# A change to a kernel

A Trainium2 kernel in raw Bass. Each change is traced through the code before it is run; then its result is given, and at the end why.

## The inputs

From the reference program:

~~~python
D_MODEL = 1024
BATCH = 1
SEQ = 512
DEPTH = 1
A_HEADS = 8
A_HEAD_DIM = 64
A_WIDTH = A_HEADS * A_HEAD_DIM
IDX_HEADS = 8
IDX_DIM = 32
TOPK_MAX = 256
DSA_BLOCK = 64
S5_WIDTH = 512
S5_GROUP = 16
S5_GROUPS = S5_WIDTH // S5_GROUP
S5_STATE = 64
DT_MIN = 0.001
DT_MAX = 0.1
GLA_HEADS = 4
GLA_DK = 64
GLA_DV = 128
GLA_QK = GLA_HEADS * GLA_DK
GLA_VW = GLA_HEADS * GLA_DV
GLA_RANK = 16
GLA_TAU = 16.0
GLA_CHUNK = 64
N_BRANCH = 3
BRANCH_WIDTH = 512
D_FF = 2816
CONV_W = 3
EPS = 1e-6
IN_SPLITS = (A_WIDTH, A_WIDTH, A_WIDTH,
             IDX_HEADS * IDX_DIM, IDX_DIM, IDX_HEADS,
             S5_WIDTH,
             GLA_QK, GLA_QK, GLA_VW, GLA_VW,
             GLA_RANK,
             N_BRANCH * D_MODEL)
D_IN = sum(IN_SPLITS)
kernel_name = 'hybrid_gated_dsa_s5_gla_trunk'
~~~

The reference program's inputs, by name, type and shape:

~~~text
x: float32 [1, 512, 1024]
c: float32 [1, 1024]
mix_mod_w: float32 [1, 1024, 3072]
mix_mod_b: float32 [1, 3072]
mix_pre_g: float32 [1, 1024]
mix_post_g: float32 [1, 1024]
w_in: float32 [1, 1024, 6968]
s5_lam_re: float32 [1, 32, 64]
s5_lam_im: float32 [1, 32, 64]
s5_log_dt: float32 [1, 32]
s5_b_re: float32 [1, 32, 64, 16]
s5_b_im: float32 [1, 32, 64, 16]
s5_c_re: float32 [1, 32, 16, 64]
s5_c_im: float32 [1, 32, 16, 64]
s5_d: float32 [1, 512]
s5_w_glu: float32 [1, 512, 1024]
gla_w_gate: float32 [1, 16, 256]
gla_b_gate: float32 [1, 256]
gla_norm_g: float32 [1, 4, 128]
w_branch: float32 [1, 3, 512, 1024]
w_out: float32 [1, 1024, 1024]
ffn_mod_w: float32 [1, 1024, 3072]
ffn_mod_b: float32 [1, 3072]
ffn_pre_g: float32 [1, 1024]
ffn_post_g: float32 [1, 1024]
ffn_w_up: float32 [1, 1024, 5632]
ffn_conv_w: float32 [1, 3, 5632]
ffn_conv_b: float32 [1, 5632]
ffn_w_down: float32 [1, 2816, 1024]
~~~

## The kernel

This version passes the check below. Parts that the changes do not touch are left out, as marked.

~~~python
from contextlib import ExitStack
import math
import concourse.bass as bass
from concourse import mybir
F32 = mybir.dt.float32
F32R = mybir.dt.float32r
U32 = mybir.dt.uint32
ALU = mybir.AluOpType
ACT = mybir.ActivationFunctionType
AX = mybir.AxisListType
P = 128
T = 512
D = 1024
NT = T // P
NK = D // P
HA, DH = 8, 64
HI, DI = 8, 32
TOPK = min(256, T // 4)
BW = 512
NB = BW // P
NBR = 3
SG, SP_, SN = 32, 16, 64
GP = SG // 2
L = P // SP_
NM = T // L
GH, GDK, GDV, GC = 4, 64, 128, 64
NC = T // GC
RANK = 16
TAU = 16.0
FF = 2816
NF = FF // P
EPS = 1e-6
# ... lines 33 to 37 left out
V_MB, V_PRE, V_POST, V_C, V_SD, V_GB, V_GN, V_FMB, V_FPRE, V_FPOST = 0, 24, 32, 40, 48, 52, 54, 58, 82, 90
V_CW, V_CB, V_LR, V_LI, V_N = 98, 230, 274, 290, 306
RING = 3
SW = 256
def count_up(parts):
    at, n = {}, 0
    for name, uses in parts:
        at[name] = n
        n += uses
    return at
SLAB = count_up([("mod", 8), ("iq", 1), ("u", 2), ("q", 2), ("k", 2), ("v", 2), ("gq", 1), ("gk", 1),
# ... lines 49 to 64 stand in the diff
        self.eng, self.sem, self.n = eng, sem, 0
    def do(self, ins):
        ins.then_inc(self.sem, 1)
        self.n += 1
    def settle(self):
        self.eng.wait_ge(self.sem, self.n)
def trunk_kernel(nc, x, c, mix_mod_w, mix_mod_b, mix_pre_g, mix_post_g, w_in, s5_lam_re, s5_lam_im, s5_log_dt,
# ... lines 72 to 75 left out
    with ctx:
        def sb(name, shape, dt=F32):
            return ctx.enter_context(nc.sbuf_tensor(name, shape, dt))
        def sem(name):
            return ctx.enter_context(nc.semaphore(name))
        def sems(name, n):
            return [sem(f"{name}{i}") for i in range(n)]
        with ExitStack() as early:
# ... lines 84 to 86 left out
            ys = region(early, "ys", [P, NBR, NB, T])
            hT = region(early, "hT", [P, NK, T])
# ... lines 89 to 94 left out
            a_v = region(early, "a_v", [P, 2048])[:, :]
            mb = region(early, "mb", [P, NT, T])
            a_idx = region(early, "a_idx", [P, 2048])[:, :]
        w_lo = sb("w_lo", [P, RING, NK * SW], F32R)
        ys_lo = sb("ys_lo", [P, NBR, NB, T], F32R)
        h_lo = sb("h_lo", [P, NK, T], F32R)
        m_lo = sb("m_lo", [P, NK, T], F32R)
        m_hi = sb("m_hi", [P, NK, T], F32R)
        fmod_slab = sb("fmod_slab", [P, NK, SW])
        ys_hi0 = sb("ys_hi0", [P, NB, T], F32R)
# ... lines 105 to 108 left out
        ys_hi1 = sb("ys_hi1", [P, NB, T], F32R)
        ys_hi2 = sb("ys_hi2", [P, NB, T], F32R)
        h_hi = sb("h_hi", [P, NK, T], F32R)
        ys_hi = (ys_hi0, ys_hi1, ys_hi2)
# ... lines 113 to 115 left out
        vT = sb("vT", [P, V_N])
        ident = sb("ident", [P, P])
        wide = sb("wide", [P, (L - 1) * SP_ + P])
        mean = sb("mean", [P, P])
        chunkmask = sb("chunkmask", [P, P])
        csil = sb("csil", [P, NK])
        mod = sb("mod", [P, 24])
        fmod = sb("fmod", [P, 24])
# ... lines 124 to 128 left out
        stat = sb("stat", [P, 64])
        amax = sb("amax", [P, NT, HA])
# ... lines 131 to 137 left out
        gemv = sb("gemv", [P, 2, SW])
        bank = [ctx.enter_context(nc.psum_tensor(f"bank{i}", [P, 512], F32)) for i in range(8)]
        x_keep = nc.dram_tensor("x_keep", (P, NK, T), F32).ap()
# ... lines 141 to 170 left out
        gq, gk, cum, e1 = (tiles(a_w1[:, 1024 * i:1024 * i + 1024], 2) for i in range(4))
        e2, e3 = (tiles(a_w1t[:, 1024 * i:1024 * i + 1024], 2) for i in range(2))
        ktok = a_w1t[:, 2048:3072].rearrange("p (a d) -> p a d", a=NT)
        tail = tiles(a_w1t[:, 3072:4096], 2)
        gv, sr, og = tiles(a_ub, NT), tiles(a_w2, GH), tiles(a_u, NT)
        sprev = ys[:, 2].rearrange("p a t -> p (a t)").rearrange("p (a c e) -> p a c e", a=2, c=NC)
        gatt = a_tmp.rearrange("p (h t q) -> p h t q", h=GH, t=NT)
        keep, osq = a_s5[:, 0:512], a_s5[:, 512:1024]
        logit, prob = tiles(a_idx[:, 0:1024], 2), tiles(a_wk[:, 0:1024], 2)
# ... lines 180 to 185 stand in the diff
        cb, gl = tiles(a_k, 4), tiles(a_v[:, 0:1024], 2)
        xo = arena[:, 0:NT * D].rearrange("p (t d) -> p t d", t=NT)
        slab_in = sems("slab_in", RING)
        slab_used = sem("slab_used")
# ... lines 190 to 200 stand in the diff
        acc_out = sems("acc_out", 4)
        side_done = sem("side_done")
        side_out = sems("side_out", 3)
        slow_done = sem("slow_done")
        slow_out = sem("slow_out")
        vstep, astep, gstep = sem("vstep"), sem("astep"), sem("gstep")
        x_in, vec_in, c_in, b_in, dt_in, small_in = (sem(n) for n in (
            "x_in", "vec_in", "c_in", "b_in", "dt_in", "small_in"))
        x_kept, x_back, u_store, ub_in, y_store, y_in, out_st = (sem(n) for n in (
# ... lines 210 to 225 left out
        p_ready = sem("p_ready")
        r_sig = sem("r_sig")
        f_abs, f_exp, f_cum, f_tail = sem("f_abs"), sem("f_exp"), sem("f_cum"), sem("f_tail")
        g_zero, g_dec, g_k = sem("g_zero"), sem("g_dec"), sem("g_k")
        carried = sem("carried")
        o_sum, o_root, o_inv, o_norm = sem("o_sum"), sem("o_root"), sem("o_inv"), sem("o_norm")
# ... lines 232 to 236 left out
        def acc(n):
            return bank[n % 4]
        def side(n):
            return bank[4 + n % 3]
        slow = bank[7]
        def acc_read(eng, n):
            eng.wait_ge(acc_done, n + 1)
        def acc_copied(eng, n):
            eng.wait_ge(acc_out[n % 4], n // 4 + 1)
        def side_read(eng, n):
            eng.wait_ge(side_done, n + 1)
        def side_copied(eng, n):
            eng.wait_ge(side_out[n % 3], n // 3 + 1)
        def slow_read(eng, n):
            eng.wait_ge(slow_done, n + 1)
# ... lines 252 to 259 left out
        def rows(w):
            return w.rearrange("(k p) n -> p k n", p=P)
# ... lines 262 to 264 left out
        def o_part(b):
            return og[:, 2 * (b // 2):2 * (b // 2) + 2, :].rearrange("p t (h d e) -> p t d h e", h=2, d=2)[:, :, b % 2]
        @block.sync
        def _(sp):
            def load(s, view, src):
                if s >= RING:
                    sp.wait_ge(slab_used, s - RING + 1)
                sp.dma_start(view, src).then_inc(slab_in[s % RING], 16)
# ... lines 273 to 279 left out
            slabs("mod", mix_mod_w[0], 0, 8)
            slabs("iq", win, C_IQ, 1)
            slabs("u", win, C_U, 2)
            slabs("q", win, C_AQ, 2)
            slabs("k", win, C_AK, 2)
            half_slabs("v", win, C_AV)
            slabs("gq", win, C_GQ, 1)
            slabs("gk", win, C_GK, 1)
            half_slabs("gv", win, C_GV)
# ... lines 289 to 296 stand in the diff
                    jj, i = step // NBR, step % NBR
                    for m, (w, kt, col) in enumerate(((win, NK, C_GL + D * i), (w_branch[0, i], NB, 0))):
                        s = SLAB["merge"] + 2 * step + m
                        sp.wait_ge(slab_used, it * 12 + (s - RING + 1 - 12))
                        sp.dma_start(slab_k(s)[:, 0:kt, :], rows(w[:, bass.ds(it * (2 * SW) + (col + SW * (jj - 2)), SW)])
                                     ).then_inc(slab_in[s % RING], 16)
                    sp.wait_ge(fmod_used, it * 6 + (step - 5))
                    sp.dma_start(fmod_slab[:, :, :], rows(ffn_mod_w[0][:, bass.ds(it * (6 * SW) + SW * (step - 6), SW)])
                                 ).then_inc(fmod_in, 16)
            slabs("out", w_out[0], 0, 4)
            up = ffn_w_up[0]
            with sp.Fori(0, 3) as it:
                for m in range(6):
                    s, half, pair = SLAB["up"] + m, m % 2, m // 2
                    at = sp.snap(it * (3 * SW) + (FF * half + SW * pair))
                    free = sp.snap(it * 6 + (s - RING + 1))
                    sp.wait_ge(slab_used, free)
                    sp.dma_start(slab_k(s), rows(up[:, bass.ds(at, SW)])).then_inc(slab_in[s % RING], 16)
            for m in range(18, 22):
                s, col = SLAB["up"] + m, FF * (m % 2) + SW * (m // 2)
# ... lines 317 to 320 left out
            for n in range(8):
                acc_copied(sp, ACC["xo"] + n)
                tok, col = slice(P * (n % NT), P * (n % NT) + P), slice(BW * (n // NT), BW * (n // NT) + BW)
# ... lines 324 to 326 left out
        def _(pool):
# ... lines 328 to 385 left out
            for b in range(4):
                side_copied(pool, SIDE["y"] + b)
            for j in range(L):
                pool.dma_start(y_dram[:, :, j, :].rearrange("g p m -> p g m"),
                               yblk[SP_ * j:SP_ * j + SP_, :, :]).then_inc(y_store, 16)
            pool.wait_ge(y_store, 16 * L)
            pool.dma_start(yback, y_dram.rearrange("(a g) p j m -> (g p) a (j m)", a=NB)).then_inc(y_in, 16)
            pool.memset(a_tmp, 0.0).then_inc(g_zero, 1)
            pool.memset(sprev[:, :, 0, :], 0.0).then_inc(g_zero, 1)
# ... lines 395 to 420 stand in the diff
                pool.tensor_copy(dst[s], cols[:, :, :, 2 * s:2 * s + 2]).then_inc(taps, 1)
            with pool.Fori(1, 3) as it:
                for s in range(3):
                    n = ACC["up"] + 4 * s - 9
                    pool.wait_ge(acc_out[n % 4], it * 3 + (n // 4 + 1))
                    pool.tensor_copy(dst[s], cols[:, :, :, bass.ds(it * 6 + 2 * s, 2)]).then_inc(taps, 1)
            for s in range(2):
                acc_copied(pool, ACC["up"] + 4 * (6 + s) + 3)
                pool.tensor_copy(dst[s], cols[:, :, :, 18 + 2 * s:20 + 2 * s]).then_inc(taps, 1)
        @block.scalar
        def _(act):
            st = Steps(act, astep)
            def copy(dst, src, signal, scale=1.0):
                act.activation(dst, src, ACT.Copy, scale=scale).then_inc(signal, 1)
            def acc_copy(n, dst, src=None, scale=1.0):
                acc_read(act, n)
                copy(dst, acc(n)[:, :] if src is None else src, acc_out[n % 4], scale)
            def side_copy(n, dst, src=None, scale=1.0):
                side_read(act, n)
                copy(dst, side(n)[:, :] if src is None else src, side_out[n % 3], scale)
            def squares(k, src, norm, signal):
                if k >= 2:
                    act.wait_ge(sq_used, (NK - 1) * norm + k - 1)
                act.activation(sq[:, k % 2], src, ACT.Square).then_inc(signal, 1)
            def root(name):
# ... lines 446 to 448 left out
            for v, n in ((mix_mod_b, 24), (mix_pre_g, 8), (mix_post_g, 8), (c, 8), (s5_d, 4), (gla_b_gate, 2),
                         (gla_norm_g, 4), (ffn_mod_b, 24), (ffn_pre_g, 8), (ffn_post_g, 8)):
                src = v[0] if n != 4 or v.shape[-1] != GDV else v[0].rearrange("a b -> (a b)")
# ... lines 452 to 467 left out
            for d in range(2):
                part = slice(SN * d, SN * d + SN)
# ... lines 470 to 542 left out
            for a in range(GH):
                acc_read(act, ACC["gr"] + a)
                act.activation(sr[:, a], acc(ACC["gr"] + a)[:, :], ACT.Sigmoid).then_inc(r_sig, 1)
            for a in range(2):
                n = SIDE["z"] + a
                side_read(act, n)
                act.activation(e1[:, a], side(n)[:, :], ACT.Abs, bias=vT[:, V_GB + a:V_GB + a + 1]).then_inc(f_abs, 1)
            act.wait_ge(f_abs, 2)
            act.activation(e1, e1, ACT.Exp, scale=-1.0).then_inc(f_exp, 1)
            act.wait_ge(f_exp, 1)
            act.activation(e1, e1, ACT.Ln, bias=1.0).then_inc(f_exp, 1)
            for a in range(NB):
                n = ACC["glu"] + 2 * a + 1
                acc_read(act, n)
                if a >= 2:
# ... lines 558 to 568 stand in the diff
                    w = P * (tt + 1)
                    side_copied(act, s_use(i))
                    if i >= 2:
                        side_read(act, pt_use(i - 2))
                    act.activation(prob[:, i % 2, 0:w], logit[:, i % 2, 0:w], ACT.Exp, scale=-1.0,
                                   bias=amax[:, tt, h:h + 1], accum_out=asum[:, tt, h:h + 1]).then_inc(p_ready, 1)
# ... lines 575 to 602 stand in the diff
                    for q in range(2):
                        n = ACC["merge"] + 4 * step + q
                        act.wait_ge(acc_done, it * 24 + (n + 1))
                        act.wait_ge(acc_out[(n - 2) % 4], it * 6 + ((n - 2) // 4 + 1))
                        act.activation(msig[:, q], acc(n)[:, :], ACT.Sigmoid).then_inc(acc_out[n % 4], 1)
                    s = SLAB["merge"] + 2 * step + 2
                    top(s, 12, it)
                    top(s + 1, 12, it, NB)
            act.wait_ge(slab_in[(s + 1) % RING], 16 * ((SLAB["out"] + 1) // RING + 1))
            act.activation(w_hi[:, 1, NB * SW:], ring[:, (s + 1) % RING, NB * SW:], ACT.Copy).then_inc(half_top, 1)
# ... lines 613 to 683 left out
        def _(dve):
# ... lines 685 to 700 left out
            def modulate(part, slab, count, signal, it=0, per=0):
                for k in range(NK):
                    if k == 0:
                        ts(part, slab[:, 0, :], csil[:, 0:1], None, ALU.mult).then_inc(signal, 1)
                    else:
                        dve.wait_ge(signal, it * per + (count + k))
                        stt(part, slab[:, k, :], csil[:, k:k + 1], part, ALU.mult, ALU.add).then_inc(signal, 1)
# ... lines 708 to 725 left out
            S = [sc[:, i, :] for i in range(28)]
# ... lines 727 to 876 left out
            for a in range(NB):
                stt(yback[:, a], tiles(a_u, NB)[:, a], vT[:, V_SD + a:V_SD + a + 1], yback[:, a],
                    ALU.mult, ALU.add).then_inc(yd_ready, 1)
            for a in range(GH):
                n = ACC["gr"] + a
                dve.wait_ge(r_sig, a + 1)
                tt_(sr[:, a], sr[:, a], acc(n)[:, :], ALU.mult).then_inc(acc_out[n % 4], 1)
            for a in range(2):
# ... lines 885 to 887 left out
                ts(cum[:, a], side(n)[:, :], vT[:, V_GB + a:V_GB + a + 1], 0.0, ALU.add, ALU.min
                   ).then_inc(side_out[n % 3], 1)
# ... lines 890 to 895 left out
            for a in range(2):
                dve.tensor_tensor_scan(cum[:, a], keep, cum[:, a], 0.0, ALU.mult, ALU.add).then_inc(f_cum, 1)
            dve.wait_ge(f_cum, 2)
            cc = cum.rearrange("p a t -> p (a t)").rearrange("p (c t) -> p c t", t=GC)
            tt_(tail.rearrange("p a t -> p (a t)").rearrange("p (c t) -> p c t", t=GC),
                cc[:, :, GC - 1:GC].broadcast_to([P, 2 * NC, GC]), cc, ALU.subtract).then_inc(f_tail, 1)
            for a in range(NB):
                n = ACC["glu"] + 2 * a
                acc_copied(dve, n + 1)
# ... lines 905 to 917 stand in the diff
                if i >= 2 and (i - 2) % HA == HA - 1:
                    tt = (i - 2) // HA
                    dve.wait_ge(p_ready, HA * (tt + 1))
                    st.do(dve.reciprocal(asum[:, tt], asum[:, tt]))
                    st.settle()
# ... lines 923 to 986 stand in the diff
                    dve.wait_ge(fmod_in, it * 96 + 16 * (step + 1))
                    n = SIDE["fmod"] + step
                    dve.wait_ge(side_out[(n - 2) % 3], it * 2 + ((n - 2) // 3 + 1))
                    modulate(gemv[:, step % 2], fmod_slab, NK * step, gemv_k, it, 6 * NK)
                    for q in range(2):
                        n = ACC["merge"] + 4 * step + q
                        m = merged[:, bass.ds(it * 4 + (2 * jj + q), 1), :].squeeze(1)
                        dve.wait_ge(acc_done, it * 24 + (n + 3))
                        dve.wait_ge(acc_out[n % 4], it * 6 + (n // 4 + 1))
                        dst = m if i == 0 else mtmp
                        tt_(dst, acc(n + 2)[:, :], msig[:, q], ALU.mult).then_inc(acc_out[(n + 2) % 4], 1)
                        dve.wait_ge(acc_out[(n + 2) % 4], it * 6 + ((n + 2) // 4 + 1))
                        if i:
                            tt_(m, m, mtmp, ALU.add).then_inc(merge_sum, 1)
                            dve.wait_ge(merge_sum, it * 8 + (4 * jj + 2 * (i - 1) + q + 1))
                        if i == 2:
                            hi, lo = (x[:, bass.ds(it * 4 + (2 * jj + q), 1), :].squeeze(1) for x in (m_hi, m_lo))
                            dve.tensor_copy(hi, m).then_inc(m_split, 1)
                            dve.wait_ge(m_split, it * 8 + (4 * jj + 2 * q + 1))
                            tt_(lo, m, hi.bitcast(F32), ALU.subtract).then_inc(m_split, 1)
                        s = SLAB["merge"] + 2 * step + 2 + q
                        rest(s, 12, it, NB if q else NK)
                    n = SIDE["fmod"] + step
                    dve.wait_ge(side_done, it * 6 + (n + 1))
                    stt(fmod[:, bass.ds(it * 12 + 2 * step, 2)], side(n)[:, 0:2], float(D),
                        vT[:, bass.ds(it * 12 + (V_FMB + 2 * step), 2)], ALU.mult, ALU.add).then_inc(side_out[n % 3], 1)
            dve.wait_ge(half_top, 1)
            s = SLAB["out"] + 1
            tt_(w_lo[:, s % RING, NB * SW:], ring[:, s % RING, NB * SW:], w_hi[:, 1, NB * SW:].bitcast(F32), ALU.subtract
# ... lines 1016 to 1027 stand in the diff
                side_copied(dve, SIDE["fmod"] + step)
            st.do(tt_(fpost[:, :], fmod[:, 16:24], vT[:, V_FPOST:V_FPOST + NK], ALU.mult))
            stt(fpre[:, :], fmod[:, 8:16], 1.0, vT[:, V_FPRE:V_FPRE + NK], ALU.add, ALU.mult).then_inc(fmod_ready, 1)
            def residual(factor, signal):
                base = st.n
                for k in range(NK + 2):
                    if k < NK:
# ... lines 1035 to 1042 left out
            tt_(post[:, :], mod[:, 16:24], vT[:, V_POST:V_POST + NK], ALU.mult).then_inc(side_out[SIDE["modg"] % 3], 1)
            side_copied(dve, SIDE["modg"])
            inverse_rms(1, SLOW["rms1"])
            dve.wait_ge(x_back, 16)
# ... lines 1047 to 1051 left out
            for k in range(NK):
                tt_(hT[:, k], x1[:, k], rb, ALU.mult).then_inc(hx, 1)
# ... lines 1054 to 1105 left out
        def _(pe):
            def mm(dst, w, moving, start, stop, signal=None, **kw):
                ins = pe.matmul(dst, w, moving, start=start, stop=stop, **kw)
                if signal is not None:
                    ins.then_inc(signal, 1)
            def take(s):
                pe.wait_ge(slab_in[s % RING], 16 * (s // RING + 1))
            def acc_free(n):
                if n >= 4:
                    acc_copied(pe, n - 4)
            def side_free(n):
                if n >= 3:
                    side_copied(pe, n - 3)
# ... lines 1119 to 1123 left out
            def split_tile(n, s, q, moving, kt=NK, ready=None):
                for k in range(kt):
                    if ready is not None:
                        pe.wait_ge(ready, k + 1)
                    for i, (wp, mp) in enumerate(PARTS):
                        w = (w_hi[:, split_no(s) % 2], w_lo[:, s % RING])[wp].rearrange("p (k n) -> p k n", n=SW)
                        first, last = k == i == 0, k == kt - 1 and i == 2
                        mm(acc(n)[:, :], w[:, k, P * q:P * q + P], moving[mp][:, k], first, last,
                           acc_done if last else slab_used if first and q == 0 else None)
# ... lines 1133 to 1149 left out
            def modulate(use, j, part, signal, last):
                for q in range(2):
                    mm(side(use)[:, 2 * j + q:2 * j + q + 1], part[:, P * q:P * q + P], mean[:, 0:1], True, True,
                       side_done if last and q else signal if last or q else None)
# ... lines 1154 to 1224 left out
            for d in range(2):
                n, part = SIDE["lag"] + d, slice(SN * d, SN * d + SN)
# ... lines 1227 to 1238 left out
            for hf in range(2):
                for cc in range(2):
                    n = SIDE["state"] + 2 * hf + cc
                    side_free(n)
                    for g in range(16 * hf, 16 * hf + 16):
                        part = slice(SN * (g % 2), SN * (g % 2) + SN)
                        col = NM * (g // 2 % 8)
# ... lines 1246 to 1252 left out
            for b in range(4):
                n = SIDE["y"] + b
                side_free(n)
                part = slice(SN * (b % 2), SN * (b % 2) + SN)
# ... lines 1257 to 1263 left out
            token_tiles("gv")
# ... lines 1265 to 1270 left out
            for half in range(2):
                take(SLAB["glu"] + half)
            pe.wait_ge(g_ready, NB)
            for a in range(NB):
                for half in range(2):
                    n, s = ACC["glu"] + 2 * a + half, SLAB["glu"] + half
                    acc_free(n)
                    for k in range(NB):
# ... lines 1279 to 1284 stand in the diff
                    part, w = slice(DH * (h % 2), DH * (h % 2) + DH), P * (tt + 1)
                    side_free(n)
                    mm(side(n)[:, 0:w], q_sb[part, h // 2, P * tt:P * tt + P], k_sb[part, h // 2, 0:w], True, True,
                       side_done)
                if 1 <= i <= NT * HA:
                    n = pt_use(i - 1)
                    side_free(n)
                    pe.wait_ge(p_ready, i)
                    for j in range((i - 1) // HA + 1):
                        ins = pe.transpose(side(n)[:, P * j:P * j + P], prob[:, (i - 1) % 2, P * j:P * j + P],
                                           ident[:, :])
                    ins.then_inc(side_done, 1)
                if i >= 2:
                    tt, h = (i - 2) // HA, (i - 2) % HA
                    if h == 0:
                        slow_copied(pe, SLOW["pv"] + tt - 1)
                    side_copied(pe, pt_use(i - 2))
                    for j in range(tt + 1):
# ... lines 1303 to 1308 stand in the diff
                slow_copied(pe, SLOW["pv"] + tt)
# ... lines 1310 to 1381 stand in the diff
                    for q in range(2):
                        mm(side(n)[:, q:q + 1], gemv[:, step % 2, P * q:P * q + P], mean[:, 0:1], True, True,
                           side_done if q else fmod_used)
            pe.wait_ge(m_split, 2 * NK)
            for k in range(NK + 1):
                if k < NK:
                    s = SLAB["out"] + k // 2
# ... lines 1389 to 1399 left out
                if k in (3, 5, 7, 8):
# ... lines 1401 to 1403 left out
                    pe.wait_ge(gemv_k, NK * (12 + j + 1))
# ... lines 1405 to 1427 left out
            for j in range(NF // 2):
# ... lines 1429 to 1431 left out
                for kk in range(2):
                    tok = slice(T * kk, T * kk + T)
# ... lines 1434 to 1477 left out
~~~

## The check

Each version is built for the chip and then run in the instruction-level simulator with its race detector on. The run must end, and the outputs must be finite and agree with the reference within bounds. A version can fail by a data race, a semaphore race, a deadlock, NaN or inf, wrong values, a read of memory that it has not written, or a refusal by the build. The simulator fills memory that was never written with NaN and refuses most reads of bytes that still belong to an earlier tile.

## Change 1, to the kernel above

~~~diff
--- before.py
+++ after.py
@@ -49,16 +49,24 @@
                  ("gv", 2), ("gr", 2), ("glu", 2), ("merge", 24), ("out", 4), ("up", 22), ("down", 11), ("end", 0)])
 PARTS = ((0, 0), (0, 1), (1, 0))
 ACC = count_up([("x", NK), ("iq", 2), ("ik", 1), ("lr", 1), ("iw", 1), ("u", 4), ("q", 4), ("k", 4), ("v", 4),
-                ("gq", 2), ("gk", 2), ("gv", 4), ("gr", 4), ("glu", 8), ("merge", 48), ("out", 8), ("up", 44),
+                ("gq", 2), ("gk", 2), ("gv", 4), ("gr", 4), ("glu", 8), ("kt", 2), ("gatt", 4), ("kv", 4), ("o", 4), ("ot", 4), ("merge", 48), ("out", 8), ("up", 44),
                 ("down", 4), ("xo", 8)])
 SIDE = count_up([("vec", 1), ("mod", 1), ("ctr", 2), ("dots", 24), ("w1", 8), ("lag", 2), ("shift", 8), ("state", 4),
-                 ("y", 4), ("z", 2), ("att", 64), ("ya", 4), ("kt", 2), ("kv", 4), ("gatt", 4),
-                 ("o", 4), ("ot", 4), ("fmod", 12), ("modg", 1), ("down", 3)])
+                 ("y", 4), ("z", 2), ("att", 64), ("ya", 4), ("fmod", 12), ("modg", 1), ("down", 3)])
 SLOW = count_up([("rms0", 1), ("pv", 4), ("rms1", 1), ("rms2", 1), ("down", 1), ("rms3", 1)])
 def s_use(i):
     return SIDE["att"] + max(2 * i - 1, 0)
 def pt_use(i):
     return SIDE["att"] + min(2 * i + 2, 2 * NT * HA - 1)
+PE_GLA = {3: ("kt", 0), 4: ("kt", 1), 6: ("gatt", 0), 7: ("gatt", 1), 8: ("gatt", 2), 9: ("gatt", 3), 11: ("kv", 0),
+          12: ("kv", 1), 20: ("o", 0), 21: ("o", 1), 22: ("o", 2), 23: ("o", 3), 28: ("ot", 0), 29: ("ot", 1),
+          30: ("ot", 2), 31: ("ot", 3)}
+ACT_GLA = {0: ("decay", 0), 4: ("kt", 0), 5: ("kt", 1), 21: ("o", 0), 22: ("o", 1), 23: ("o", 2), 24: ("o", 3),
+           25: ("root", 0)}
+DVE_GLA = {1: ("decay", 0), 8: ("gatt", 0), 9: ("gatt", 1), 10: ("gatt", 2), 11: ("gatt", 3), 12: ("kv", 0),
+           13: ("kv", 1), 14: ("kv", 2), 15: ("kv", 3), 16: ("kv", 4), 17: ("kv", 5), 18: ("kv", 6), 21: ("sum", 0),
+           22: ("sum", 1), 23: ("sum", 2), 24: ("sum", 3), 25: ("inverse", 0), 26: ("norm", 0), 27: ("norm", 1),
+           29: ("out", 0), 30: ("out", 1), 31: ("out", 2), 32: ("out", 3)}
 DOWN_ORDER = (7, 0, 1, 2, 3, 4, 5, 6)
 class Steps:
     def __init__(self, eng, sem):
@@ -180,6 +188,7 @@
         probT = tiles(a_s5[:, 1536:2560], 2)
         ytok = tiles(a_ph, NT)
         merged, x1 = tiles(a_w1, NK), a_w1t[:, 0:4096].rearrange("p (k t) -> p k t", k=NK)
+        modg_slab = a_v.rearrange("p (k n) -> p k n", k=NK)
         msig, mtmp = tiles(a_wk[:, 0:1024], 2), a_wk[:, 1024:1536]
         yT = ys[:, 0:2].rearrange("p b a t -> p (b a) t")
         ff = tiles(arena[:, 0:NF * T], NF)
@@ -190,11 +199,11 @@
         w_top, w_ready = sem("w_top"), sem("w_ready")
         half_top, half_ready = sem("half_top"), sem("half_ready")
         h_top, h_split = sem("h_top"), sem("h_split")
-        y2_top, y2_ready = sem("y2_top"), sem("y2_ready")
+        y_top, y_split = sem("y_top"), sem("y_split")
         m_split = sem("m_split")
         h2_top, h2_ready = sem("h2_top"), sem("h2_ready")
         ff_top, ff_split = sem("ff_top"), sem("ff_split")
-        fmod_in, modg_in = sem("fmod_in"), sem("modg_in")
+        fmod_in, modg_in = sem("fmod_in"), sems("modg_in", 2)
         fmod_used = sem("fmod_used")
         mod_k, gemv_k = sem("mod_k"), sem("gemv_k")
         acc_done = sem("acc_done")
@@ -289,8 +298,7 @@
             slabs("gr", win, C_GR, 2)
             for j in range(2):
                 load(SLAB["glu"] + j, slab_k(SLAB["glu"] + j, BW), rows(s5_w_glu[0][:, BW * j:BW * j + BW]))
-            for n in range(SIDE["o"], SIDE["o"] + 4):
-                side_read(sp, n)
+            acc_read(sp, ACC["o"] + 3)
             sp.sem_inc(fmod_used, 1)
             with sp.Fori(1, 3) as it:
                 for step in range(6):
@@ -395,26 +403,27 @@
             st.do(pool.memset(keep, 1.0))
             st.settle()
             pool.memset(keep.rearrange("p (c t) -> p c t", c=NC)[:, :, 0:1], 0.0).then_inc(g_zero, 1)
-            acc_read(pool, ACC["gr"] + GH - 1)
+            acc_copied(pool, ACC["ot"])
+            pool.dma_start(x1, x_keep).then_inc(x_back, 16)
             side_copied(pool, s_use(NT * HA - 1))
-            pool.wait_ge(p_ready, NT * HA)
-            parts = [(hT, h_hi, h_lo), (ys[:, 0], ys_hi0, ys_lo[:, 0]), (ys[:, 1], ys_hi1, ys_lo[:, 1])]
-            for i, (src, hi, lo) in enumerate(parts):
-                if i == 1:
+            slow_read(pool, SLOW["pv"] + NT - 1)
+            for i in range(NBR):
+                if i == 0:
                     for tt in range(NT):
                         side_copied(pool, SIDE["ya"] + tt)
+                if i == 1:
+                    acc_copied(pool, ACC["glu"] + 6)
                 if i == 2:
-                    acc_copied(pool, ACC["glu"] + 6)
-                pool.tensor_copy(hi[:, :, :], src[:, :, :] if i == 0 else src).then_inc(h_top, 1)
-                pool.wait_ge(h_top, i + 1)
-                pool.tensor_tensor(lo[:, :, :] if i == 0 else lo, src[:, :, :] if i == 0 else src,
-                                   hi[:, :, :].bitcast(F32), ALU.subtract).then_inc(h_split, 1)
-            side_copied(pool, SIDE["ot"])
-            pool.dma_start(x1, x_keep).then_inc(x_back, 16)
+                    for h in range(GH):
+                        acc_copied(pool, ACC["ot"] + h)
+                pool.tensor_copy(ys_hi[i][:, :, :], ys[:, i]).then_inc(y_top, 1)
+                pool.wait_ge(y_top, i + 1)
+                pool.tensor_tensor(ys_lo[:, i], ys[:, i], ys_hi[i][:, :, :].bitcast(F32), ALU.subtract
+                                   ).then_inc(y_split, 1)
             for j in range(4):
-                pool.wait_ge(fmod_used, 12 + j + 1)
-                pool.dma_start(fmod_slab[:, :, :], rows(mix_mod_w[0][:, 2 * D + SW * j:2 * D + SW * j + SW])
-                               ).then_inc(modg_in, 16)
+                pool.wait_ge(fmod_used, max(13, 12 + j))
+                pool.dma_start((fmod_slab[:, :, :], modg_slab)[j % 2], rows(mix_mod_w[0][:, 2 * D + SW * j:2 * D + SW * j + SW])
+                               ).then_inc(modg_in[j % 2], 16)
             cols = vT[:, V_CW:V_CW + 8 * NF].rearrange("p (j h n) -> p j h n", j=4, h=2)
             dst = [cs[:, s].rearrange("p j (h n) -> p j h n", h=2) for s in range(3)]
             for s in range(3):
@@ -558,11 +567,26 @@
                     acc_copied(act, n - 5)
                 act.activation(msig[:, a % 2], acc(n)[:, :], ACT.Sigmoid).then_inc(acc_out[n % 4], 1)
             acc_copied(act, ACC["glu"] + 6)
-            act.wait_ge(f_cum, 2)
-            act.activation(e1, cum, ACT.Exp, scale=1.0 / TAU).then_inc(g_dec, 1)
-            act.activation(e2, cum, ACT.Exp, scale=-1.0 / TAU).then_inc(g_dec, 1)
-            act.wait_ge(f_tail, 1)
-            act.activation(e3, tail, ACT.Exp, scale=1.0 / TAU).then_inc(g_dec, 1)
+            def gla(part, b):
+                if part == "decay":
+                    act.wait_ge(f_cum, 2)
+                    act.activation(e1, cum, ACT.Exp, scale=1.0 / TAU).then_inc(g_dec, 1)
+                    act.activation(e2, cum, ACT.Exp, scale=-1.0 / TAU).then_inc(g_dec, 1)
+                    act.wait_ge(f_tail, 1)
+                    act.activation(e3, tail, ACT.Exp, scale=1.0 / TAU).then_inc(g_dec, 1)
+                elif part == "kt":
+                    n = ACC["kt"] + b
+                    acc_copy(n, ktok[:, :, P * b:P * b + P], acc(n)[:, :].rearrange("p (t d) -> p t d", t=NT))
+                elif part == "o":
+                    n = ACC["o"] + b
+                    acc_read(act, n)
+                    st.do(act.activation(o_part(b), acc(n)[:, :].rearrange("p (t h e) -> p t h e", t=2, h=2), ACT.Copy))
+                    if b:
+                        act.wait_ge(o_sum, b)
+                    act.activation(osq, acc(n)[:, :], ACT.Square).then_inc(acc_out[n % 4], 1)
+                else:
+                    act.wait_ge(o_sum, NT + 1)
+                    act.activation(stat[:, 16:32], stat[:, 16:32], ACT.Sqrt).then_inc(o_root, 1)
             for i in range(NT * HA + 1):
                 if i < NT * HA:
                     tt, h = i // HA, i % HA
@@ -575,28 +599,21 @@
                 if i >= 1:
                     n, w = pt_use(i - 1), P * ((i - 1) // HA + 1)
                     side_copy(n, probT[:, (i - 1) % 2, 0:w], side(n)[:, 0:w])
+                if i in ACT_GLA:
+                    gla(*ACT_GLA[i])
             for tt in range(NT):
                 n = SIDE["ya"] + tt
                 side_copy(n, ys[:, 0, :, P * tt:P * tt + P], side(n)[:, :].rearrange("p (a q) -> p a q", a=NB))
-            for a in range(2):
-                n = SIDE["kt"] + a
-                side_copy(n, ktok[:, :, P * a:P * a + P], side(n)[:, :].rearrange("p (t d) -> p t d", t=NT))
-            for b in range(4):
-                n = SIDE["o"] + b
-                side_read(act, n)
-                st.do(act.activation(o_part(b), side(n)[:, :].rearrange("p (t h e) -> p t h e", t=2, h=2), ACT.Copy))
-                if b:
-                    act.wait_ge(o_sum, b)
-                act.activation(osq, side(n)[:, :], ACT.Square).then_inc(side_out[n % 3], 1)
-            act.wait_ge(o_sum, NT + 1)
-            act.activation(stat[:, 16:32], stat[:, 16:32], ACT.Sqrt).then_inc(o_root, 1)
             def top(s, per=0, it=0, kt=NK):
                 act.wait_ge(slab_in[s % RING], it * (16 * per // RING) + 16 * (s // RING + 1))
                 if split_no(s) >= 2:
                     act.wait_ge(slab_used, it * per + (s - 1))
                 act.activation(w_hi[:, split_no(s) % 2, 0:kt * SW], ring[:, s % RING, 0:kt * SW], ACT.Copy
                                ).then_inc(w_top, 1)
+            side_copied(act, s_use(NT * HA - 1))
             top(SLAB["merge"])
+            for k in range(NK):
+                copy(h_hi[:, k], hT[:, k], h_top)
             top(SLAB["merge"] + 1, kt=NB)
             with act.Fori(0, 2) as it:
                 for step in range(6):
@@ -905,13 +922,53 @@
                 tt_(ys[:, 1, a].rearrange("p (m j) -> p j m", j=L),
                     acc(n)[:, :].rearrange("p (j m) -> p j m", j=L),
                     msig[:, a % 2].rearrange("p (j m) -> p j m", j=L), ALU.mult).then_inc(acc_out[n % 4], 1)
-            dve.wait_ge(g_dec, 3)
-            for a in range(2):
-                acc_copied(dve, ACC["gq"] + a)
-                acc_copied(dve, ACC["gk"] + a)
-            stt(gq, gq, GDK ** -0.5, e1, ALU.mult, ALU.mult).then_inc(g_k, 1)
-            tt_(e2, gk, e2, ALU.mult).then_inc(g_k, 1)
-            tt_(e3, gk, e3, ALU.mult).then_inc(g_k, 1)
+            def gla(part, b):
+                if part == "decay":
+                    dve.wait_ge(g_dec, 3)
+                    for a in range(2):
+                        acc_copied(dve, ACC["gq"] + a)
+                        acc_copied(dve, ACC["gk"] + a)
+                    stt(gq, gq, GDK ** -0.5, e1, ALU.mult, ALU.mult).then_inc(g_k, 1)
+                    tt_(e2, gk, e2, ALU.mult).then_inc(g_k, 1)
+                    tt_(e3, gk, e3, ALU.mult).then_inc(g_k, 1)
+                elif part == "gatt":
+                    n = ACC["gatt"] + b
+                    acc_read(dve, n)
+                    dve.copy_predicated(gatt[:, b], chunkmask[:, :].bitcast(U32).unsqueeze(1).broadcast_to([P, NT, P]),
+                                        acc(n)[:, :].rearrange("p (t q) -> p t q", t=NT)).then_inc(acc_out[n % 4], 1)
+                elif part == "kv":
+                    for pr in range(2):
+                        n, cl = ACC["kv"] + 2 * pr + b % 2, b // 2
+                        acc_read(dve, n)
+                        if b == NC - 2:
+                            acc_copied(dve, ACC["kv"] + 2 * pr + (b - 1) % 2)
+                        elif b:
+                            dve.wait_ge(carried, 2 * (b - 1) + pr + 1)
+                        ins = stt(sprev[:, pr, b + 1, :], sprev[:, pr, b, :], e1[:, pr, GC * b + GC - 1:GC * b + GC],
+                                  acc(n)[:, GDV * cl:GDV * cl + GDV], ALU.mult, ALU.add)
+                        ins.then_inc(acc_out[n % 4] if b >= NC - 3 else carried, 1)
+                elif part == "sum":
+                    acc_copied(dve, ACC["o"] + b)
+                    dve.tensor_reduce(stat[:, 16 + 4 * b:20 + 4 * b], osq.rearrange("p (h e) -> p h e", h=GH),
+                                      AX.X, ALU.add).then_inc(o_sum, 1)
+                    if b == 3:
+                        dve.wait_ge(o_sum, NT)
+                        ts(stat[:, 16:32], stat[:, 16:32], 1.0 / GDV, EPS, ALU.mult, ALU.add).then_inc(o_sum, 1)
+                elif part == "inverse":
+                    dve.wait_ge(o_root, 1)
+                    dve.reciprocal(stat[:, 16:32], stat[:, 16:32]).then_inc(o_inv, 1)
+                elif part == "norm":
+                    dve.wait_ge(o_inv, 1)
+                    for c in range(2 * b, 2 * b + 2):
+                        for i in range(2):
+                            v, col = o_part(c)[:, i], 16 + 4 * c + 2 * i
+                            tt_(v, v, stat[:, col:col + 2].unsqueeze(2).broadcast_to([P, 2, GDV]), ALU.mult
+                                ).then_inc(o_norm, 1)
+                else:
+                    n = ACC["ot"] + b
+                    acc_read(dve, n)
+                    stt(ys[:, 2, b], acc(n)[:, :], vT[:, V_GN + b:V_GN + b + 1], sr[:, b], ALU.mult, ALU.mult
+                        ).then_inc(acc_out[n % 4], 1)
             dve.wait_ge(mask0_ready, 1)
             dve.wait_ge(mask_ready, NT - 1)
             for i in range(NT * HA + 2):
@@ -923,64 +980,25 @@
                     slow_read(dve, SLOW["pv"] + tt)
                     tt_(ytok[:, tt].rearrange("p (h d) -> p h d", h=HA), slow[:, :].rearrange("p (h d) -> p h d", h=HA),
                         asum[:, tt].unsqueeze(2).broadcast_to([P, HA, DH]), ALU.mult).then_inc(slow_out, 1)
-                if i >= NT * HA:
-                    continue
-                tt, h = i // HA, i % HA
-                w, n = P * (tt + 1), s_use(i)
-                side_read(dve, n)
-                if i >= 2:
-                    dve.wait_ge(p_ready, i - 1)
-                dve.tensor_tensor_reduce(logit[:, i % 2, 0:w], side(n)[:, 0:w], mb[:, tt, 0:w], -(DH ** -0.5), 3.0e38,
-                                         ALU.add, ALU.min, amax[:, tt, h:h + 1]).then_inc(side_out[n % 3], 1)
-            for pr in range(2):
-                side_read(dve, SIDE["kv"] + 2 * pr + 1)
-                for ch in range(NC - 1):
-                    n, cl = SIDE["kv"] + 2 * pr + ch % 2, ch // 2
-                    ins = stt(sprev[:, pr, ch + 1, :], sprev[:, pr, ch, :],
-                              e1[:, pr, GC * ch + GC - 1:GC * ch + GC], side(n)[:, GDV * cl:GDV * cl + GDV],
-                              ALU.mult, ALU.add)
-                    if ch >= NC - 3:
-                        ins.then_inc(side_out[n % 3], 1)
-                        side_copied(dve, n)
-                    else:
-                        st.do(ins)
-                        st.settle()
-            for h in range(GH):
-                n = SIDE["gatt"] + h
-                side_read(dve, n)
-                dve.copy_predicated(gatt[:, h], chunkmask[:, :].bitcast(U32).unsqueeze(1).broadcast_to([P, NT, P]),
-                                    side(n)[:, :].rearrange("p (t q) -> p t q", t=NT)).then_inc(side_out[n % 3], 1)
-            for b in range(4):
-                side_copied(dve, SIDE["o"] + b)
-                dve.tensor_reduce(stat[:, 16 + 4 * b:20 + 4 * b], osq.rearrange("p (h e) -> p h e", h=GH),
-                                  AX.X, ALU.add).then_inc(o_sum, 1)
-            dve.wait_ge(o_sum, NT)
-            ts(stat[:, 16:32], stat[:, 16:32], 1.0 / GDV, EPS, ALU.mult, ALU.add).then_inc(o_sum, 1)
-            dve.wait_ge(o_root, 1)
-            dve.reciprocal(stat[:, 16:32], stat[:, 16:32]).then_inc(o_inv, 1)
-            dve.wait_ge(o_inv, 1)
-            for b in range(4):
-                for i in range(2):
-                    v, col = o_part(b)[:, i], 16 + 4 * b + 2 * i
-                    tt_(v, v, stat[:, col:col + 2].unsqueeze(2).broadcast_to([P, 2, GDV]), ALU.mult).then_inc(o_norm, 1)
+                if i < NT * HA:
+                    tt, h = i // HA, i % HA
+                    w, n = P * (tt + 1), s_use(i)
+                    side_read(dve, n)
+                    if i >= 2:
+                        dve.wait_ge(p_ready, i - 1)
+                    dve.tensor_tensor_reduce(logit[:, i % 2, 0:w], side(n)[:, 0:w], mb[:, tt, 0:w], -(DH ** -0.5),
+                                             3.0e38, ALU.add, ALU.min, amax[:, tt, h:h + 1]).then_inc(side_out[n % 3], 1)
+                if i in DVE_GLA:
+                    gla(*DVE_GLA[i])
             def rest(s, per=0, it=0, kt=NK):
                 dve.wait_ge(w_top, it * per + (split_no(s) + 1))
                 tt_(w_lo[:, s % RING, 0:kt * SW], ring[:, s % RING, 0:kt * SW],
                     w_hi[:, split_no(s) % 2, 0:kt * SW].bitcast(F32), ALU.subtract).then_inc(w_ready, 1)
-            slow_read(dve, SLOW["pv"] + NT - 1)
-            for h in range(GH):
-                n = SIDE["ot"] + h
-                side_read(dve, n)
-                stt(ys[:, 2, h], side(n)[:, :], vT[:, V_GN + h:V_GN + h + 1], sr[:, h], ALU.mult, ALU.mult
-                    ).then_inc(side_out[n % 3], 1)
             rest(SLAB["merge"])
+            for k in range(NK):
+                dve.wait_ge(h_top, k + 1)
+                tt_(h_lo[:, k], hT[:, k], h_hi[:, k].bitcast(F32), ALU.subtract).then_inc(h_split, 1)
             rest(SLAB["merge"] + 1, kt=NB)
-            for h in range(GH):
-                side_copied(dve, SIDE["ot"] + h)
-                dve.tensor_copy(ys_hi2[:, h], ys[:, 2, h]).then_inc(y2_top, 1)
-            for h in range(GH):
-                dve.wait_ge(y2_top, h + 1)
-                tt_(ys_lo[:, 2, h], ys[:, 2, h], ys_hi2[:, h].bitcast(F32), ALU.subtract).then_inc(y2_ready, 1)
             with dve.Fori(0, 2) as it:
                 for step in range(6):
                     jj, i = step // NBR, step % NBR
@@ -1016,12 +1034,12 @@
                 ).then_inc(half_ready, 1)
             rest(SLAB["out"] + 2)
             for j in range(4):
-                dve.wait_ge(modg_in, 16 * (j + 1))
+                dve.wait_ge(modg_in[j % 2], 16 * (j // 2 + 1))
                 if j < 2:
                     side_copied(dve, SIDE["fmod"] + 10 + j)
                 else:
                     dve.wait_ge(fmod_used, 12 + j)
-                modulate(gemv[:, j % 2], fmod_slab, NK * (12 + j), gemv_k)
+                modulate(gemv[:, j % 2], (fmod_slab, modg_slab)[j % 2], NK * (12 + j), gemv_k)
                 if j == 1:
                     rest(SLAB["out"] + 3)
             for step in range(9, 12):
@@ -1279,6 +1297,60 @@
                         mm(acc(n)[:, :], slab_k(s, BW)[:, k, P * a:P * a + P], yback[:, k], k == 0, k == NB - 1,
                            acc_done if k == NB - 1 else slab_used if k == 0 and a == 0 and half == 0
                            else slab_used if k == 0 and a == NB - 1 and half == 1 else None)
+            def gla(part, b):
+                if part == "kt":
+                    n = ACC["kt"] + b
+                    acc_free(n)
+                    pe.wait_ge(g_k, 3)
+                    for tt in range(NT):
+                        ins = pe.transpose(acc(n)[:, P * tt:P * tt + P], e3[:, b, P * tt:P * tt + P], ident[:, :])
+                    ins.then_inc(acc_done, 1)
+                elif part == "gatt":
+                    n, half = ACC["gatt"] + b, slice(GDK * (b % 2), GDK * (b % 2) + GDK)
+                    acc_free(n)
+                    for tt in range(NT):
+                        tok = slice(P * tt, P * tt + P)
+                        mm(acc(n)[:, tok], e2[half, b // 2, tok], gq[half, b // 2, tok], True, True,
+                           acc_done if tt == NT - 1 else None)
+                elif part == "kv":
+                    acc_copied(pe, ACC["kt"] + b)
+                    for hf in range(2):
+                        n, rws = ACC["kv"] + 2 * b + hf, slice(GC * hf, GC * hf + GC)
+                        acc_free(n)
+                        for cl in range(4 - hf):
+                            ch = 2 * cl + hf
+                            for d in range(2):
+                                half = slice(GDK * d, GDK * d + GDK)
+                                mm(acc(n)[half, GDV * cl:GDV * cl + GDV],
+                                   ktok[rws, ch // 2, P * b + GDK * d:P * b + GDK * d + GDK],
+                                   gv[rws, ch // 2, GDV * (2 * b + d):GDV * (2 * b + d) + GDV], True, True,
+                                   acc_done if cl == 3 - hf and d else None)
+                elif part == "o":
+                    n, half = ACC["o"] + b, slice(GDK * (b % 2), GDK * (b % 2) + GDK)
+                    if b == 0:
+                        for h in range(GH):
+                            acc_copied(pe, ACC["gatt"] + h)
+                        for kv in range(4):
+                            acc_copied(pe, ACC["kv"] + kv)
+                    acc_free(n)
+                    for i in range(4):
+                        tt, h = 2 * (b // 2) + i // 2, b % 2 + 2 * (i % 2)
+                        col = slice(GDV * i, GDV * i + GDV)
+                        mm(acc(n)[:, col], gatt[:, h, tt, :], gv[:, tt, GDV * h:GDV * h + GDV], True, False,
+                           skip_group_check=True)
+                        for hf in range(2):
+                            ch = 2 * tt + hf
+                            if ch:
+                                mm(acc(n)[GC * hf:GC * hf + GC, col], gq[half, h // 2, GC * ch:GC * ch + GC],
+                                   sprev[half, h // 2, ch, :], False, True,
+                                   acc_done if i == 3 and hf else None, skip_group_check=True)
+                else:
+                    n = ACC["ot"] + b
+                    acc_free(n)
+                    pe.wait_ge(o_norm, 8)
+                    for tt in range(NT):
+                        ins = pe.transpose(acc(n)[:, P * tt:P * tt + P], og[:, tt, GDV * b:GDV * b + GDV], ident[:, :])
+                    ins.then_inc(acc_done, 1)
             for i in range(NT * HA + 2):
                 if i < NT * HA:
                     n, tt, h = s_use(i), i // HA, i % HA
@@ -1303,6 +1375,8 @@
                         mm(slow[:, DH * h:DH * h + DH], probT[:, i % 2, P * j:P * j + P],
                            v_sb[:, j, DH * h:DH * h + DH], j == 0, j == tt,
                            slow_done if h == HA - 1 and j == tt else None)
+                if i in PE_GLA:
+                    gla(*PE_GLA[i])
             for tt in range(NT):
                 n = SIDE["ya"] + tt
                 side_free(n)
@@ -1310,72 +1384,17 @@
                 for a in range(NB):
                     ins = pe.transpose(side(n)[:, P * a:P * a + P], ytok[:, tt, P * a:P * a + P], ident[:, :])
                 ins.then_inc(side_done, 1)
-            pe.wait_ge(g_k, 3)
-            for a in range(2):
-                n = SIDE["kt"] + a
-                side_free(n)
-                for tt in range(NT):
-                    ins = pe.transpose(side(n)[:, P * tt:P * tt + P], e3[:, a, P * tt:P * tt + P], ident[:, :])
-                ins.then_inc(side_done, 1)
-            for pr in range(2):
-                side_copied(pe, SIDE["kt"] + pr)
-                for hf in range(2):
-                    n, rws = SIDE["kv"] + 2 * pr + hf, slice(GC * hf, GC * hf + GC)
-                    side_free(n)
-                    for cl in range(4 - hf):
-                        ch = 2 * cl + hf
-                        for d in range(2):
-                            part = slice(GDK * d, GDK * d + GDK)
-                            mm(side(n)[part, GDV * cl:GDV * cl + GDV],
-                               ktok[rws, ch // 2, P * pr + GDK * d:P * pr + GDK * d + GDK],
-                               gv[rws, ch // 2, GDV * (2 * pr + d):GDV * (2 * pr + d) + GDV], True, True,
-                               side_done if cl == 3 - hf and d else None)
-            for h in range(GH):
-                n, part = SIDE["gatt"] + h, slice(GDK * (h % 2), GDK * (h % 2) + GDK)
-                side_free(n)
-                for tt in range(NT):
-                    tok = slice(P * tt, P * tt + P)
-                    mm(side(n)[:, tok], e2[part, h // 2, tok], gq[part, h // 2, tok], True, True,
-                       side_done if tt == NT - 1 else None)
-            for h in range(GH):
-                side_copied(pe, SIDE["gatt"] + h)
-            for b in range(4):
-                n, part = SIDE["o"] + b, slice(GDK * (b % 2), GDK * (b % 2) + GDK)
-                side_free(n)
-                for i in range(4):
-                    tt, h = 2 * (b // 2) + i // 2, b % 2 + 2 * (i % 2)
-                    col = slice(GDV * i, GDV * i + GDV)
-                    mm(side(n)[:, col], gatt[:, h, tt, :], gv[:, tt, GDV * h:GDV * h + GDV], True, False,
-                       skip_group_check=True)
-                    for hf in range(2):
-                        ch = 2 * tt + hf
-                        if ch:
-                            mm(side(n)[GC * hf:GC * hf + GC, col], gq[part, h // 2, GC * ch:GC * ch + GC],
-                               sprev[part, h // 2, ch, :], False, True,
-                               side_done if i == 3 and hf else None, skip_group_check=True)
-            pe.wait_ge(o_norm, 8)
-            for h in range(GH):
-                n = SIDE["ot"] + h
-                side_free(n)
-                for tt in range(NT):
-                    ins = pe.transpose(side(n)[:, P * tt:P * tt + P], og[:, tt, GDV * h:GDV * h + GDV], ident[:, :])
-                ins.then_inc(side_done, 1)
-            for n in range(SIDE["ya"], SIDE["ya"] + NT):
-                side_copied(pe, n)
-            for n in range(SIDE["ot"], SIDE["ot"] + GH):
-                side_copied(pe, n)
-            acc_copied(pe, ACC["glu"] + 6)
-            pe.wait_ge(h_split, 3)
-            pe.wait_ge(y2_ready, GH)
             with pe.Fori(0, 2) as it:
                 for step in range(6):
                     i, s = step % NBR, SLAB["merge"] + 2 * step
                     for m, moving, kt in ((0, (h_hi, h_lo), NK), (1, (ys_hi[i], ys_lo[:, i]), NB)):
                         pe.wait_ge(w_ready, it * 12 + (split_no(s) + m + 1))
+                        if m:
+                            pe.wait_ge(y_split, i + 1)
                         for q in range(2):
                             n = ACC["merge"] + 4 * step + 2 * m + q
                             pe.wait_ge(acc_out[n % 4], it * 6 + n // 4)
-                            split_tile(n, s + m, q, moving, kt)
+                            split_tile(n, s + m, q, moving, kt, h_split if step == m == q == 0 else None)
                     n = SIDE["fmod"] + step
                     pe.wait_ge(gemv_k, it * (6 * NK) + NK * (step + 1))
                     pe.wait_ge(side_out[n % 3], it * 2 + n // 3)
~~~

### Trace

1. Hunks in order.
 - ACC gains kt 2, gatt 4, kv 4, o 4, ot 4; SIDE loses those 18. Three slot tables are added.
 - `modg_slab` is a view of `a_v`. `y2_*` becomes `y_top`/`y_split`; `modg_in` becomes two semaphores.
 - SP gates `fmod_used` on `acc_read(sp, ACC["o"] + 3)`.
 - Pool loads `x1` earlier, splits all three `ys` branches, and alternates two modg slabs.
 - ACT, DVE and PE run GLA parts inside the attention loop. ACT and DVE split `hT`. PE's merge waits use `h_split` and `y_split`.

2. Numbering. glu is ACC 41-48, kt 49-50, gatt 51-54, kv 55-58, o 59-62, ot 63-66, merge 67-114, out 115, up 123. PE emits at i=3,4 kt; 6-9 gatt; 11,12 kv (two uses each); 20-23 o; 28-31 ot. That is ascending, so `acc_done >= n+1` names the right use. SIDE: ya 120-123, fmod 124. The shift of 18 is 0 mod 3; the shift of ACC is 2 mod 4, and every printed user computes `n % 4` and `n // 4`.

3. Does each ACC use signal exactly once? On `acc_done`: kt and ot signal on the last transpose, gatt at `tt == NT - 1`, kv at `cl == 3 - hf and d`, and o at `i == 3 and hf`, where ch = 2*tt+1 is nonzero. On `acc_out`: kt by ACT, gatt by DVE, o by the Square, ot by DVE. For kv, b=5 signals uses 56 and 58 and b=6 signals 55 and 57. Once each.

4. Carry chain. b=0 gives `carried` 1 and 2; b=1 waits 1 and 2; b=5 waits 9 and 10, which b=4 supplies. b=6 is NC-2 and waits `acc_copied` on the odd bank, which b=5 raised. Could `carried` already be nonzero? It stands declared among the GLA semaphores, and no printed line used it before. Left-out lines could, so this closes only on printed code.

5. Deadlock, early trips. ACT i=0 decay needs f_cum and f_tail, both issued by DVE before its loop. DVE i=1 waits g_dec 3, after its own logit 1. PE i=3 waits g_k 3. ACT copies kt at i=4,5. gatt2 (53) needs 49 copied, gatt3 (54) needs 50: ACT i=5, which needs PE only through i=5. DVE takes gatt at i=8-11. PE i=11 kv0 needs 51 and 52 (DVE 8, 9); PE i=12 kv1 needs 53 and 54 (DVE 10, 11). DVE 11 needs score 11, issued at the top of PE 11. No cycle.

6. Middle trips. DVE kv runs i=12-18, and its first needs use 57 from PE 12, whose own waits reach back to DVE 11 and ACT exp 11. PE i=20 o waits for gatt and kv, complete at DVE 18. ACT i=22 waits o_sum 1 from DVE 21, which waits ACT 21's Square. At i=24 the scale step makes o_sum 5. ACT i=25 root needs that; before it, ACT needs logit 25, which DVE issues before `inverse`. DVE i=25 opens with `slow_read` of pv 2, signalled in PE i=25 from p_ready 25. All move forward.

7. Last trips. Norm at DVE 26, 27 brings o_norm to 8; PE 28 waits 8. ot3 is PE 31, DVE 32; DVE's loop reaches 33 and its `continue` is gone, so entry 32 runs. ACT's last key is 25 of 0..32. All entries are executed.

8. Are in-place overlays still ordered? `sprev` is `ys[:, 2]`, and DVE overwrites it at `out` after `acc_read` of ot, and PE issues o before ot with matmuls completing in program order, as the Trainium skill's PSUM page has it. `x1` covers e2, e3, ktok and tail; Pool waits `acc_copied(pool, ACC["ot"])`, that is acc_out[3] >= 16, after kt, gatt and kv have run. osq is a_s5[512:1024], probT starts at 1536, keep ends at 512: disjoint.

9. PSUM hazards. kv puts hf=0 and hf=1, which are different row tiles, in different uses and banks. o opens each column with start=True, then accumulates before the next column's start clears the bank's bits; finished columns receive no later add. GLA is on banks 0-3, scores on 4-6, pv on 7. ScalarE, VectorE and PE each alternate through acc_done/acc_out, so no bank is shared at one time.

10. Merge entry. PE n=67 waits acc_out[3] >= 16, which is ot0 copied; 68 waits acc_out[0] >= 17, ot1. `h_split` reaches 8 and is waited k+1 on the first tile. `y_split` is waited i+1 before branch i. ACT order is top, eight h copies, top; DVE's is rest, eight h_lo, rest. These match, so no cross wait.

11. New `ys` split. Pool i=0 waits all ya copies; PE's ya3 follows DVE's ytok at i=33, later than ot3. i=2 waits all four ot copies. `y_top` orders hi before lo. ACT writes `h_hi` after its ya copies, and DVE's `rest` waits `w_top` behind them, so neither precedes the end of attention on PE.

12. SBUF reuse not printed. Does `fmod_slab` lie on bytes that attention still reads at i=24? SP now opens it after o3 at i=23, where it formerly followed all attention. Allocation lines are left out, so the overlap cannot be shown; the gate names exactly the reads of o. The same holds for `ys_hi` against `hT`.

13. modg slabs. j=0 and 1 wait fmod_used 13, j=2 waits 14, j=3 waits 15. Count 14 follows PE's use of gemv j=0, hence DVE's read of `fmod_slab`; 15 likewise for `modg_slab`. DVE waits 16, 16, 32, 32 on its own slab's semaphore, so two DMAs in flight never share one. `a_v` holds 2048 elements = NK*SW. At 13 attention's reads of it are long past, and `gl` comes with the FFN.

14. Weighing. Counts, bank rotation and waits all close on printed lines. The riskiest new access is the `fmod_slab` load during attention, closed by `acc_read(sp, ACC["o"] + 3)` only as far as the layout can be seen. The forecast is a pass, with a data race through an unseen overlay as the main alternative.

Verdict before the run: it passes the check (chance of passing: 73 in 100).

### Result

The version passed the check.

## Why change 1 passed

A near version failed with a semaphore race:

~~~text
SemaphoreRace: DVE (I-3156) waits for semaphore $118 modg_in >= 16, which can be met by Pool (I-537) (incremented it to 16) and also by Pool (I-539) (incremented it to 32): on hardware the wait may pass after either.
~~~

From that version to this one:

~~~diff
--- before.py
+++ after.py
@@ -204,5 +204,5 @@
         h2_top, h2_ready = sem("h2_top"), sem("h2_ready")
         ff_top, ff_split = sem("ff_top"), sem("ff_split")
-        fmod_in, modg_in = sem("fmod_in"), sem("modg_in")
+        fmod_in, modg_in = sem("fmod_in"), sems("modg_in", 2)
         fmod_used = sem("fmod_used")
         mod_k, gemv_k = sem("mod_k"), sem("gemv_k")
@@ -424,5 +424,5 @@
                 pool.wait_ge(fmod_used, max(13, 12 + j))
                 pool.dma_start((fmod_slab[:, :, :], modg_slab)[j % 2], rows(mix_mod_w[0][:, 2 * D + SW * j:2 * D + SW * j + SW])
-                               ).then_inc(modg_in, 16)
+                               ).then_inc(modg_in[j % 2], 16)
             cols = vT[:, V_CW:V_CW + 8 * NF].rearrange("p (j h n) -> p j h n", j=4, h=2)
             dst = [cs[:, s].rearrange("p j (h n) -> p j h n", h=2) for s in range(3)]
@@ -1035,5 +1035,5 @@
             rest(SLAB["out"] + 2)
             for j in range(4):
-                dve.wait_ge(modg_in, 16 * (j + 1))
+                dve.wait_ge(modg_in[j % 2], 16 * (j // 2 + 1))
                 if j < 2:
                     side_copied(dve, SIDE["fmod"] + 10 + j)
~~~

The place most open to a fault is the pair of gate loads that may now be in flight together. Pool waits `max(13, 12 + j)`, so j=0 and j=1 both start at `fmod_used` 13, one into `fmod_slab` and one into `modg_slab`. The near version counted both on one `modg_in`. Its message says DVE's wait for 16 can be met by Pool (I-537), which took it to 16, and also by I-539, which took it to 32. The two loads are likely j=0 and j=1.

The passing code has `sems("modg_in", 2)`, `.then_inc(modg_in[j % 2], 16)` and `dve.wait_ge(modg_in[j % 2], 16 * (j // 2 + 1))`. The waits become 16, 16, 32, 32, two on each semaphore. Reuse is ordered too: load 2 waits `fmod_used` 14 and load 3 waits 15, which PE raises after multiplying the vector that DVE made from that same slab.

The rule is in the message, and in the Trainium skill's DMA page: each DMA posts increments from up to 16 independent engines, so two in flight need a semaphore each where a wait is to count only one of them.

The moved GLA parts hold by `acc_free`, `acc_copied`, `carried` and the order of the slot tables.

The trace in hindsight. The forecast was right. Step 13 decided it: it found that loads 0 and 1 share the gate 13 and that each has its own semaphore, the exact point of the near version. Step 14 instead ranked the `fmod_slab` load during attention as riskiest.

Step 4 is false in "on the odd bank": the uses awaited are 56 and 58, banks 0 and 2; only the half index is odd.

Steps 4, 12 and 13 lean on left-out lines: earlier users of `carried`, the overlays of `fmod_slab` and `ys_hi`, and what reads `a_v` or writes `gl`. The pass settles these for the simulator's race detector; no chip run is shown.

To carry over. When a change lets two DMA loads that were serialized start behind the same gate, check that each load in flight has its own completion semaphore, unless every wait counts all of them, and that the next load on that semaphore is ordered after the wait for the first count, or after the increments which that wait counts.
